# A change to a kernel

A Trainium2 kernel in Tile. Each change is traced through the code before it is run; then its result is given, and at the end why.

## The inputs

From the reference program:

~~~python
D_MODEL = 1024
BATCH = 1
SEQ = 2048
DEPTH = 1
CHUNK = 64
Q_BLOCK = 128
N_MEM = 256
EPS = 1e-6
FOX_HEADS = 8
FOX_HEAD_DIM = 64
FOX_WIDTH = FOX_HEADS * FOX_HEAD_DIM
GDN_HEADS = 4
GDN_HEAD_DIM = 128
GDN_WIDTH = GDN_HEADS * GDN_HEAD_DIM
CONV_K = 4
MEM_HEADS = 4
MEM_HEAD_DIM = 128
MEM_WIDTH = MEM_HEADS * MEM_HEAD_DIM
N_BRANCH = 3
BRANCH_WIDTH = 512
IN_SIZES = (FOX_WIDTH, FOX_WIDTH, FOX_WIDTH, FOX_HEADS, FOX_WIDTH,
            GDN_WIDTH, GDN_WIDTH, GDN_WIDTH, GDN_HEADS, GDN_HEADS, GDN_WIDTH,
            MEM_WIDTH, MEM_WIDTH,
            N_BRANCH * D_MODEL)
N_IN = sum(IN_SIZES)
kernel_name = 'hybrid_fox_gdn_memory_gated_merge'
_drawn_inputs = setup_inputs
def setup_inputs(seed: int = 0) -> dict:
    key = jax.random.key(seed)
    ks = jax.random.split(key, 16)
    f32 = jnp.float32
    x = jax.random.normal(ks[0], (BATCH, SEQ, D_MODEL), f32)
    mem = jax.random.normal(ks[1], (BATCH, N_MEM, D_MODEL), f32)
    norm_g = 1.0 + 0.02 * jax.random.normal(ks[2], (DEPTH, D_MODEL), f32)
    w_in = jax.random.normal(ks[3], (DEPTH, D_MODEL, N_IN), f32) * (D_MODEL ** -0.5)
    b_fg = 1.0 + 3.0 * jax.random.uniform(ks[4], (DEPTH, FOX_HEADS), f32)
    b_merge = 0.02 * jax.random.normal(ks[5], (DEPTH, N_BRANCH * D_MODEL), f32)
    conv_w = jax.random.normal(ks[6], (DEPTH, CONV_K, 3 * GDN_WIDTH), f32) * (CONV_K ** -0.5)
    a_log = jnp.log(jax.random.uniform(ks[7], (DEPTH, GDN_HEADS), f32, 1.0, 16.0))
    dt0 = jnp.exp(jax.random.uniform(ks[8], (DEPTH, GDN_HEADS), f32,
                                     float(np.log(1e-3)), float(np.log(1e-1))))
    dt_bias = dt0 + jnp.log(-jnp.expm1(-dt0))
    gdn_norm_g = 1.0 + 0.02 * jax.random.normal(ks[9], (DEPTH, GDN_HEAD_DIM), f32)
    mem_norm_g = 1.0 + 0.02 * jax.random.normal(ks[10], (DEPTH, D_MODEL), f32)
    w_mem_kv = jax.random.normal(ks[11], (DEPTH, D_MODEL, 2 * MEM_WIDTH), f32) * (D_MODEL ** -0.5)
    w_branch = jax.random.normal(ks[12], (DEPTH, N_BRANCH, BRANCH_WIDTH, D_MODEL), f32) * (BRANCH_WIDTH ** -0.5)
    w_out = jax.random.normal(ks[13], (DEPTH, D_MODEL, D_MODEL), f32) * (0.5 * D_MODEL ** -0.5)
    final_norm_g = 1.0 + 0.02 * jax.random.normal(ks[14], (D_MODEL,), f32)
    return {'x': x, 'mem': mem, 'norm_g': norm_g, 'w_in': w_in, 'b_fg': b_fg,
            'b_merge': b_merge, 'conv_w': conv_w, 'a_log': a_log, 'dt_bias': dt_bias,
            'gdn_norm_g': gdn_norm_g, 'mem_norm_g': mem_norm_g, 'w_mem_kv': w_mem_kv,
            'w_branch': w_branch, 'w_out': w_out, 'final_norm_g': final_norm_g}
def setup_inputs(seed=0):
    import zlib
    import numpy as np
    out = dict(_drawn_inputs(seed))
    spreads = {}
    factors = {'mem': 3.612,
     'norm_g': 8.0,
     'b_merge': 21.69,
     'gdn_norm_g': 64.0,
     'mem_norm_g': 8.0,
     'w_mem_kv': 3.419,
     'final_norm_g': 8.257}
    for name, (base, spread) in spreads.items():
        noise = np.random.default_rng([zlib.crc32(name.encode()), seed]).standard_normal(out[name].shape)
        drawn = base * np.exp(spread * noise) if base else spread * noise
        out[name] = __import__('jax').numpy.asarray(drawn.astype(out[name].dtype))
    for name, factor in factors.items():
        out[name] = (out[name] * factor).astype(out[name].dtype)
    return out
~~~

## The kernel

This version passes the check below. Parts that the changes do not touch are left out, as marked.

~~~python
import collections
import heapq
import itertools
from contextlib import ExitStack
import concourse.bass as bass
import concourse.tile as tile
from concourse import mybir
from concourse.masks import make_identity
from concourse._compat import with_exitstack
F32 = mybir.dt.float32
F32R = mybir.dt.float32r
BF16 = mybir.dt.bfloat16
# ... lines 13 to 17 left out
P = 128
EPS = 1e-6
INF = float("inf")
class Plan:
# ... lines 22 to 34 left out
    def op(self, eng, dur, after=0.0):
# ... lines 36 to 38 left out
    def act(self, n, after=0.0):
        return self.op("act", 0.17 + 0.00085 * n, after)
    def dve(self, n, after=0.0):
        return self.op("dve", 0.15 + 0.00105 * n, after)
    def pool(self, n, after=0.0):
        return self.op("pool", 0.19 + 0.0022 * n, after)
    def dma(self, kb=0.0, after=0.0):
# ... lines 46 to 49 left out
    def add(self, gen, first=False):
        part = [gen, None]
        try:
            part[1] = next(gen)
        except StopIteration:
            return
        self.parts.insert(0 if first else len(self.parts), part)
    def run(self, last):
        last = [last, next(last)]
# ... lines 59 to 61 left out
        while self.parts or last or self.events:
            while self.events and self.events[0][0] <= self.pe:
                heapq.heappop(self.events)[2]()
            order = self.parts + ([last] if last else [])
            for part in order:
                if when(part) <= self.pe:
                    break
            else:
                self.pe = min([when(part) for part in order] + [e[0] for e in self.events[:1]], default=self.pe)
                if self.pe == INF:
# ... lines 72 to 76 left out
            except StopIteration:
                if part is last:
                    last = None
# ... lines 80 to 83 left out
        self.pl, self.left, self.asked = pl, n, collections.deque()
# ... lines 85 to 99 left out
        self.pl, self.q = pl, collections.deque()
# ... lines 101 to 104 left out
        while any(f is fn for f, _ in self.q):
# ... lines 106 to 109 left out
class Ring:
# ... lines 111 to 114 left out
    def take(self, name):
        k = self.i % len(self.free)
        self.i += 1
        self.free[k] = INF
# ... lines 119 to 122 left out
class Banks:
    class User:
# ... lines 125 to 129 left out
        def take(self, name):
# ... lines 131 to 134 left out
            b.free[k] = self.mine[k] = INF
# ... lines 136 to 148 left out
def tile_trunk(ctx, tc, x, mem, norm_g, w_in, w_v, w_lg, b_fg, b_mg, conv_w, a_log, dt_b,
               gdn_g, mem_g, w_kv, w_br, w_out, final_g, out):
    nc = tc.nc
    S, D = x.shape
    NM = mem.shape[0]
    KT = D // P
    NG = S // 512
# ... lines 156 to 158 left out
    pl = Plan()
    const = ctx.enter_context(tc.tile_pool(name="const", bufs=1))
    dram = ctx.enter_context(tc.tile_pool(name="dram", bufs=1, space=DRAM))
# ... lines 162 to 174 left out
    def move(dst, src, kb=0.0, after=0.0):
        nc.sync.dma_start(dst, src)
        return pl.dma(kb, after)
# ... lines 178 to 192 left out
    dzb = [dram.tile([P, 4, 512], F32, name=f"dzb{g}") for g in range(NG)]
# ... lines 194 to 214 left out
        after = pl.op("act", 1.6, after)
# ... lines 216 to 224 left out
    HA = list(range((NG + 1) // 2))
    HB = list(range((NG + 1) // 2, NG))
# ... lines 227 to 235 left out
    hready = [INF] * NG
    hhalf = [INF] * 2
# ... lines 238 to 306 left out
    def there(*cells):
        return lambda: max(c[2] if c else INF for c in cells)
# ... lines 309 to 499 left out
    mem_s = {"left": 4 * NG, "kv": 0, "q": 0, "pr": 0, "y": 0, "PT": 0, "nready": INF, "ready": INF}
# ... lines 501 to 504 left out
    def part_memory():
# ... lines 506 to 511 left out
        with tc.tile_pool(name="mn", bufs=1) as mn:
# ... lines 513 to 520 left out
            yield (lambda: 0.0 if mem_s["kv"] == 8 else INF), 0.0
        with tc.tile_pool(name="mm", bufs=2) as mp:
            mem_s.update(mp=mp, ready=pl.pe + 1.0)
            yield (lambda: 0.0 if mem_s["left"] == 0 else INF), 0.0
# ... lines 525 to 539 left out
        pt, kb = rc.take("ptkv")
# ... lines 541 to 555 left out
    def part_mem_attn(n, g, h, qh, ql, tq):
        mp, mkh, mkl, mvh, mvl = (mem_s[n] for n in ("mp", "mkh", "mkl", "mvh", "mvl"))
        yield (lambda: 0.0 if mem_s["pr"] == n and mem_s["y"] >= n - 1 else INF), 0.0
# ... lines 559 to 561 left out
        for t2 in range(2):
# ... lines 563 to 570 left out
            st = mp.tile([P, 4, 2], F32, tag="mst", name="mst")
            nc.vector.tensor_reduce(st[:, 0], psc, AX.X, ALU.max)
            nc.vector.tensor_scalar(st[:, 1], st[:, 0], -msc, None, ALU.mult)
            t1 = pl.op("dve", 0.8, pl.pe + pl.LAT)
            pr = mp.tile([P, 2, NM], F32, tag="pr", name="pr")
            for a in range(2):
                nc.scalar.activation(pr[:, a], psc[:, a], AF.Exp, bias=st[:, 1, a:a + 1], scale=msc,
                                     accum_out=st[:, 2, a:a + 1])
            t1 = pl.op("act", 1.0, t1)
            rc.done(kb, t1)
            nc.vector.reciprocal(st[:, 3], st[:, 2])
            for a in range(2):
                nc.vector.tensor_scalar(pr[:, a], pr[:, a], st[:, 3, a:a + 1], None, ALU.mult)
            prs.append((pr, pl.op("dve", 0.6, t1)))
        for t2 in range(2):
            pr, t1 = prs[t2]
            yield later(t1, rc.when, lambda: 0.0 if mem_s["PT"] == n else INF), 0.44
# ... lines 588 to 600 left out
        po, kb = rc.take("pom")
# ... lines 602 to 609 left out
        yield later(e - AHEAD, lambda: 0.0 if mem_s["y"] == n else INF), 0.0
# ... lines 611 to 620 left out
    def part_gdn_a():
        with tc.tile_pool(name="ga", bufs=2) as ga:
            nxt = {}
            def load_chunk(c):
                g, cc = divmod(c, 4)
                kqv = ga.tile([P, 12, P], F32, tag="kqv", name="kqv")
                move(kqv, dgq[g][:, cc], 768)
                Gb = ga.tile([P, 4, P], F32, tag="Gb", name="Gb")
                nxt[c] = kqv, Gb, move(Gb, dG[g][:, cc * P:(cc + 1) * P].partition_broadcast(P), 256) + 1.0
            for c in range(NCH):
                g, cc = divmod(c, 4)
                yield (lambda: 0.0 if ("conv", g) in done else INF), 0.0
# ... lines 633 to 720 left out
    v_s = {"left": KT // 2, "ready": INF, "done": False}
# ... lines 722 to 756 left out
    def part_gdn_inv():
        with tc.tile_pool(name="gi", bufs=1) as gi:
            load_wv(gi)
            NB = CPS * 16
            for s in range(NSET):
# ... lines 762 to 766 left out
                tmp = gi.tile([NB, 32, 32], F32, tag="tmp", name="tmp")
                for i in range(1, 32):
                    yield t1 - AHEAD, 0.0
                    nc.vector.tensor_tensor(tmp[:, 0:i, 0:i], E[:, 0:i, 0:i],
                                            E[:, 0:i, i].unsqueeze(1).to_broadcast([NB, i, i]), ALU.mult)
                    nc.vector.tensor_reduce(E[:, 0:i, i], tmp[:, 0:i, 0:i], AX.X, ALU.add, negate=True)
                    t1 = pl.op("dve", 0.5 + 0.0033 * i * i, t1 - pl.LAT)
                yield t1 - AHEAD, 0.0
                nc.vector.tensor_copy(tmp, E.rearrange("p j i -> p i j"))
# ... lines 776 to 778 left out
                t1 = move(dinv[s][:, 1], tmp.rearrange("p j i -> p (j i)"), 512)
            yield t1 + 1.0, 0.0
            yield (lambda: 0.0 if v_s["done"] else INF), 0.0
    def part_gdn_b():
        gbs = ExitStack()
        gb = gbs.enter_context(tc.tile_pool(name="gb", bufs=1))
        dd = gb.tile([P, 2, 4, P], F32, name="dd")
        nc.gpsimd.memset(dd, 0.0)
        St0 = gb.tile([P, 4, P], F32, tag="St", name="St0", bufs=2)
        nc.gpsimd.memset(St0, 0.0)
        inv = {}
        st = {"S": St0, "lev": 0, "chain": 0, "out": 0}
        def tmp(nm, tag, n):
            return gb.tile([P, 4, P], F32, tag=tag, name=nm, bufs=n)
        def levels():
            for c in range(NCH):
                s, c8 = divmod(c, CPS)
                yield (lambda: 0.0 if st["chain"] >= c - 1 else INF), 0.0
                U = tmp("U", "U", 2)
                move(U, dau[c][:, :, 0, :], 256)
                for b in range(4):
                    r0 = c8 * 16 + b * 4
                    for t in range(2):
                        t1 = move(dd[32 * b:32 * b + 32, t, :, 32 * b:32 * b + 32],
                                  dinv[s][r0:r0 + 4, t, :].rearrange("h (j i) -> j h i", i=32), 64)
                t1 += 4.0 if c == 0 else 1.0
                yield t1, 0.0
                U32 = tmp("U32", "lv", 2)
                nc.gpsimd.tensor_tensor(U32, U, m32.unsqueeze(1).to_broadcast([P, 4, P]), ALU.mult)
                t1 = pl.pool(512, t1)
                yield later(t1, rg.when), 0.88
                pB, kb = rg.take("pB")
                pB = four(pB)
                for h in range(4):
                    nc.tensor.matmul(pB[:, h], U32[:, h], dd[:, 1, h], start=True, stop=True)
                Bs = tmp("Bs", "lv", 2)
                nc.scalar.copy(Bs, pB)
                t1 = pl.act(512, pl.pe + pl.LAT)
                rg.done(kb, t1)
                yield later(t1, rg.when), 0.88
                pP, kb = rg.take("pP")
                pP = four(pP)
                for h in range(4):
                    nc.tensor.matmul(pP[:, h], Bs[:, h], dd[:, 0, h], start=True, stop=True)
                E = tmp("E", "E", 2)
                nc.vector.tensor_tensor(E, dd[:, 0], pP, ALU.subtract)
                t1 = pl.dve(512, pl.pe + pl.LAT)
                rg.done(kb, t1)
                yield later(t1, rg.when), 0.44
                pT, kb = rg.take("pT")
                pT = four(pT)
                for h in range(4):
                    nc.tensor.transpose(pT[0:64, h, 0:64], E[0:64, h, 0:64], ident[0:64, 0:64])
                ET = gb.tile([64, 4, 64], F32, tag="ET", name="ET")
                nc.scalar.copy(ET, pT[0:64, :, 0:64])
                t1 = pl.act(256, pl.pe + pl.LAT)
                rg.done(kb, t1)
                yield later(t1, rg.when), 0.88
                pB2, kb = rg.take("pB2")
                pB2 = four(pB2)
                for h in range(4):
                    nc.tensor.matmul(pB2[:, h, 0:64], U[0:64, h, :], ET[:, h], start=True, stop=True)
                B2 = gb.tile([P, 4, 64], F32, tag="B2", name="B2")
                nc.scalar.copy(B2[64:128], pB2[64:128, :, 0:64])
                t1 = pl.act(256, pl.pe + pl.LAT)
                rg.done(kb, t1)
                yield later(t1, rg.when), 0.88
                pE, kb = rg.take("pE")
                pE = four(pE)
                for h in range(4):
                    nc.tensor.matmul(pE[0:64, h, 0:64], B2[64:128, h], E[64:128, h, 64:128], start=True, stop=True)
                nc.vector.tensor_scalar(E[0:64, :, 64:128], pE[0:64, :, 0:64], -1.0, None, ALU.mult)
                t1 = pl.dve(256, pl.pe + pl.LAT)
                rg.done(kb, t1)
                inv[c] = (E, t1)
        def chain():
            yield pl.pe + 2.0, 0.0
            for c in range(NCH):
                g, cc = divmod(c, 4)
                yield (lambda: 0.0 if st["out"] >= c - 1 else INF), 0.0
                KQ = gb.tile([P, 8, P], F32, tag="KQ", name="KQ")
                move(KQ, dkq[c], 512)
                KV = gb.tile([P, 8, P], F32, tag="KV2", name="KV2")
                move(KV, dkv[c], 512)
                Aq = tmp("Aq", "Aq", 1)
                td = move(Aq, dau[c][:, :, 1, :], 256)
                zb = tmp("zb", "zb", 1)
                move(zb, dzb[g][:, :, cc * P:(cc + 1) * P], 256)
                St = st["S"]
                yield later(td, lambda: inv[c][1] - 1.5 if c in inv else INF, rc.when), 0.88
                E, te = inv[c]
                pZ, kb = rc.take("pZ")
                pZ = four(pZ)
                for h in range(4):
                    nc.tensor.matmul(pZ[:, h], KQ[:, h], St[:, h], start=True, stop=True)
                X = tmp("X", "ch", 3)
                nc.vector.tensor_tensor(X, KV[:, 4:8], pZ, ALU.subtract)
                t1 = pl.dve(512, pl.pe + pl.LAT)
                rc.done(kb, t1)
                Se = tmp("Se", "ch", 3)
                nc.gpsimd.tensor_tensor(Se, St, bc(EGL[:, c, :], P), ALU.mult)
                ts = pl.pool(512, pl.pe)
                yield later(t1, te, rc.when), 0.88
                pY, kb = rc.take("pY")
                pY = four(pY)
                for h in range(4):
                    nc.tensor.matmul(pY[:, h], E[:, h], X[:, h], start=True, stop=True)
                Y = tmp("Y", "ch", 3)
                nc.scalar.copy(Y, pY)
                t1 = pl.act(512, pl.pe + pl.LAT)
                rc.done(kb, t1)
                yield later(t1, rc.when), 0.88
                pS, kb = rc.take("pS")
                pS = four(pS)
                for h in range(4):
                    nc.tensor.matmul(pS[:, h], KV[:, h], Y[:, h], start=True, stop=True)
                Sn = tmp("Sn", "St", 2)
                nc.vector.tensor_tensor(Sn, Se, pS, ALU.add)
                t2 = pl.dve(512, max(pl.pe + pl.LAT, ts))
                rc.done(kb, t2)
                yield later(t1, rg.when), 1.75
                pO, kb = rg.take("pO")
                pO = four(pO)
                for h in range(4):
                    nc.tensor.matmul(pO[:, h], KQ[:, 4 + h], St[:, h], start=True, stop=False)
                    nc.tensor.matmul(pO[:, h], Aq[:, h], Y[:, h], start=False, stop=True)
                st["S"] = Sn
                st["chain"] = c + 1
                pl.add(tail(c, pO, kb, zb))
        def tail(c, pO, kb, zb):
            g, cc = divmod(c, 4)
            so = gb.tile([P, 4], F32, tag="so", name="so")
            jk = gb.tile([P, P], F32, tag="jk2", name="jk2")
            for h in range(4):
                nc.scalar.activation(jk, pO[:, h], AF.Square, accum_out=so[:, h:h + 1])
            t1 = pl.op("act", 1.9, pl.pe + pl.LAT)
            yield t1 - AHEAD, 0.0
            nc.vector.scalar_tensor_tensor(so, so, 1.0 / P, WQ[:, c, :], ALU.mult, ALU.add)
            t1 = pl.op("dve", 0.3, t1)
            ro = gb.tile([P, 4], F32, tag="ro", name="ro")
            t1 = yield from rsqrt(gb, ro, so, 4, "gb", t1)
            ob = tmp("ob", "ob", 1)
            nc.vector.tensor_tensor(ob, pO, bc(ro, P), ALU.mult)
            t1 = pl.dve(512, t1)
            rg.done(kb, t1)
            yield later(t1, rc.when), 0.44
            pR, kb = rc.take("pR")
            pR = four(pR)
            for h in range(4):
                nc.tensor.transpose(pR[:, h], ob[:, h], ident)
            nc.vector.scalar_tensor_tensor(zb, pR, gn_col, zb, ALU.mult, ALU.mult)
            e = pl.dve(512, pl.pe + pl.LAT)
            rc.done(kb, e)
            yield e - AHEAD, 0.0
            hi, lo = ob.bitcast(F32R), zb.bitcast(F32R)
            nc.scalar.copy(hi, zb)
            e = pl.act(512, e)
            nc.gpsimd.tensor_sub(lo, zb, ob)
            e = pl.pool(512, e)
            yield e, 0.0
            for i, v in enumerate((ob, zb)):
                move(dyb[g][:, :, i, cc * P:(cc + 1) * P], v, 256, e)
            st["out"] = c + 1
        pl.add(chain())
        pl.add(levels())
        yield (lambda: 0.0 if st["out"] == NCH else INF), 0.0
        gbs.close()
    def part_fox():
        yield (lambda: 0.0 if state["gates_a"] else INF), 0.0
        ps1.close()
        fs = ExitStack()
        psx = fs.enter_context(tc.tile_pool(name="psx", bufs=2, space=PSUM))
        ro, rq, banks = Ring(psx, "o", 1), Ring(psx, "q", 1), Banks(psx, "s", 4)
        rs, rp = banks.user(3), banks.user(3)
        LAG = 3
        fx = fs.enter_context(tc.tile_pool(name="fx", bufs=1))
        NK, NQ = 6, 4
        KA = [fx.tile([P, 512], F32R, name=f"KA{i}") for i in range(NK)]
        KB = [fx.tile([P, 512], F32R, name=f"KB{i}") for i in range(NK)]
        QA = [fx.tile([P, 512], F32R, name=f"QA{i}") for i in range(NQ)]
        QB = [fx.tile([P, 512], F32R, name=f"QB{i}") for i in range(NQ)]
        blk = fx.tile([P, 4, P], F32, name="blk")
        Vs = [fx.tile([P, 4, 192], F32R, name=f"Vs{i}") for i in range(NK)]
        ones = fx.tile([P, P], F32R, name="ones")
        mneg = fx.tile([P, 512], F32, name="mneg")
        nc.gpsimd.memset(mneg, 0.0)
        nc.gpsimd.affine_select(mneg[:, 384:512], mneg[:, 384:512], [[-1, P]], ALU.is_ge, -1e30, base=0,
                                channel_multiplier=1)
        mnegT = fx.tile([P, P], F32, name="mnegT")
        nc.gpsimd.memset(mnegT, 0.0)
        nc.gpsimd.affine_select(mnegT, mnegT, [[1, P]], ALU.is_ge, -1e30, base=0, channel_multiplier=-1)
        for i in range(NQ):
            nc.vector.memset(QA[i][64:128].bitcast(F32), 0.0)
            nc.vector.memset(QA[i][64:66].bitcast(F32), -1.0)
        for i in range(NK):
            nc.vector.memset(KA[i][64:128].bitcast(F32), 0.0)
            nc.vector.memset(KA[i][64:68].bitcast(F32), 1.0)
            nc.vector.memset(KA[i][96:100].bitcast(F32), -1.0)
            nc.gpsimd.memset(Vs[i][:, :, P:192].bitcast(F32), 2.0)
        nc.vector.memset(ones.bitcast(F32), 2.0)
        nc.gpsimd.memset(blk, 1.0)
        nc.gpsimd.affine_select(blk, blk, [[-1, 4], [0, P]], ALU.is_ge, 0.0, base=-96, channel_multiplier=1)
        nc.gpsimd.affine_select(blk, blk, [[1, 4], [0, P]], ALU.is_ge, 0.0, base=96, channel_multiplier=-1)
        mts = [fx.tile([P, 100], F32R, name=f"mt{i}") for i in range(2)]
        for i in range(2):
            nc.vector.memset(mts[i].bitcast(F32), 0.0)
        kready, vready, qready, mready = {}, {}, {}, {}
        st = {"s": 0, "pv": 0, "L": 0, "gate": 0}
        NU = 8 * NG
        def kv(h, g):
            return (NG * h + g) % NK
        def free(h, g):
            i = NG * h + g - NK
            return 0 if i < 0 else NG * (i // NG + 1)
        def prep():
            for h in range(8):
                hp, hj = divmod(h, 2)
                r = slice(64 * hj, 64 * hj + 64)
                for g in range(NG):
                    yield (lambda: 0.0 if st["s"] >= free(h, g) else INF), 0.0
# ... lines 999 to 1003 left out
                    yield (lambda: 0.0 if st["pv"] >= free(h, g) else INF), 0.0
# ... lines 1005 to 1016 left out
        def maxima():
            load_q(0)
            load_q(1)
            for n in range(NU):
# ... lines 1021 to 1023 left out
                for ck in range(G + 1):
                    for j in range(4):
                        w = 512 if ck < G else (j + 1) * P
                        yield later(qready[n], lambda: kready.get((h, ck), INF), rs.when), max(0.11, 0.000455 * w)
# ... lines 1028 to 1047 left out
                if n + 2 < NU:
                    yield (lambda: 0.0 if st["s"] >= n + 3 - NQ else INF), 0.0
                    load_q(n + 2)
        z_feed = Feed(pl, 2)
        def sums(n, oS, acc, ta):
# ... lines 1053 to 1055 left out
            yield (lambda: ta if st["L"] == n else INF), 0.0
# ... lines 1057 to 1067 left out
            st["L"] = n + 1
# ... lines 1069 to 1112 left out
                plo = fx.tile([P, 512], F32R, tag="pl", name="plo", bufs=LAG + 1)
# ... lines 1114 to 1118 left out
        def values():
            for n in range(NU):
# ... lines 1121 to 1124 left out
                yield (lambda: mready.get(n, INF) if st["L"] >= n - 2 and st["gate"] >= n - 1 else INF), 0.0
# ... lines 1126 to 1131 left out
                def add(t, c0, w, ph, t1):
                    def f():
                        if t:
                            nc.gpsimd.tensor_add(acc[:, c0:512], acc[:, c0:512], ph[:, 0:w].bitcast(F32))
                        else:
                            nc.gpsimd.tensor_copy(acc, ph.bitcast(F32))
                        fill["ta"] = pl.pool(w, t1)
                    pl.at(t1 - 0.4, f)
                for t in range(NT + LAG):
                    if t < NT:
# ... lines 1142 to 1160 left out
                        if t == NT - 1:
                            st["s"] = n + 1
                    if t >= LAG:
# ... lines 1164 to 1168 left out
                        yield later(lambda: item[5] if len(item) > 4 else INF,
                                    lambda: vready.get((h, item[0] // 4), INF)), 2 * max(0.11, 0.000455 * item[2])
# ... lines 1171 to 1174 left out
                yield (lambda: 0.0 if n < OB or n - OB in stored else INF), 0.0
# ... lines 1176 to 1186 left out
                st["pv"] = n + 1
                if n < NU - LAST:
                    pl.at(tl + 1.0, lambda n=n, oS=oS: move(dL[n][0:1], oS[64:65], 2))
                def gate(oT=oT, za=za, e=e):
                    nc.gpsimd.tensor_mul(oT, oT, za)
                    pl.pool(512, e)
                    st["gate"] += 1
# ... lines 1194 to 1199 left out
        yield (lambda: 0.0 if state["pv"] == NU else INF), 0.0
# ... lines 1201 to 1237 left out
    def in_job(j, evac, groups=None, **kw):
        groups = range(NG) if groups is None else groups
        return Job(w_in[j if j < 8 else j - 4], f"in{j}_{list(groups)[0]}", groups, hx, evac, **kw)
    def dense():
# ... lines 1242 to 1275 left out
        mr = lambda g: mem_s["ready"] if mem_s["q"] - mem_s["PT"] < 2 else INF
# ... lines 1277 to 1279 left out
        jobs += [in_job(28 + i, ev_silu(dzb, i)) for i in range(4)]
# ... lines 1281 to 1385 left out
        def fox_at(n):
            return lambda: 0.0 if state["pv"] >= n else INF
        ya = {}
        adone = [False] * (NG + 1)
        def load_ya():
            for g in range(NG):
                yield (lambda: 0.0 if (adone[g - 2] if g > 1 else not g or adone[-1]) else INF), 0.0
# ... lines 1393 to 1415 left out
        yield (lambda: 0.0 if state["fox"] else INF), 0.0
# ... lines 1417 to 1443 left out
        def new_merged(u):
            merged[u] = [f3.tile([P, KT, 256], F32R, tag=t, name=t, bufs=2) for t in ("mh", "ml")] + [0.0]
        def branch_half(u):
            g, v = divmod(u, 2)
            cs = slice(256 * v, 256 * v + 256)
            for k in range(4):
                yield (lambda: 0.0 if (g, k) in ya else INF), 0.0
            new_merged(u)
            for d in range(0, 8, 2):
                yield ra.when, 0.0
                if todo:
                    load_pair(*todo.popleft())
                for _ in range(min(2, len(wo_left))):
                    load_wo(wo_left.popleft())
                    if not wo_left:
                        move(fg, final_g.partition_broadcast(P), 512)
                gt, pp = pairs.popleft()
                ps, kb = ra.take("pba")
                ps = ps.rearrange("p (a n) -> p a n", a=2)
                for a in range(2):
                    for k in range(4):
                        yield there(W[0, d + a], ya[g, k]), 0.36
                        wh, wl, _ = W[0, d + a]
                        yh, yl, _ = ya[g, k]
                        nc.tensor.matmul(ps[:, a], wh[:, k, :], yh[:, cs], start=(k == 0), stop=False)
                        nc.tensor.matmul(ps[:, a], wh[:, k, :], yl[:, cs], start=False, stop=False)
                        nc.tensor.matmul(ps[:, a], wl[:, k, :], yh[:, cs], start=False, stop=(k == 3))
                gt, e, w = gated(ps, (gt, pp))
                ra.done(kb, e)
                halves(u, d, 2, gt, w)
            adone[g], adone[-1] = v == 1, True
        tiles = {"on": 0, "done": 0}
        def finish(row, xt, s2, e):
            yield e - AHEAD, 0.0
            ss = f3.tile([P, 1], F32, tag="ss3", name="ss3", bufs=2)
            nc.vector.tensor_tensor(ss, s2[:, 0:1], s2[:, 1:2], ALU.add)
            nc.vector.tensor_scalar(ss, ss, 1.0 / D, EPS, ALU.mult, ALU.add)
            rs = f3.tile([P, 1], F32, tag="rs3", name="rs3", bufs=2)
            e = yield from rsqrt(f3, rs, ss, 1, "f3", pl.op("dve", 0.4, e))
            for hf in range(2):
                cs = slice(hf * 512, (hf + 1) * 512)
                nc.vector.scalar_tensor_tensor(xt[:, cs], xt[:, cs], rs, fg[:, cs], ALU.mult, ALU.mult)
                e = pl.dve(512, e)
                yield e - AHEAD, 0.0
                move(out[row:row + P, cs], xt[:, cs], 256, e)
            tiles["done"] += 1
        def out_half(u):
            mh, ml, tm = merged.pop(u)
            for t in range(2):
                row = u * 256 + t * P
                n = tiles["on"]
                yield (lambda: 0.0 if tiles["done"] >= n - 1 else INF), 0.0
                tiles["on"] += 1
                xt = f3.tile([P, D], F32, tag="x3", name="x3", bufs=2)
                move(xt, x[row:row + P, :], 512)
                ts = slice(t * P, (t + 1) * P)
                jk = None
                s2 = f3.tile([P, 2], F32, tag="s23", name="s23", bufs=2)
                for hf in range(2):
                    cs = slice(hf * 512, (hf + 1) * 512)
                    yield later(tm, ro.when), 0.0
                    ps, kb = ro.take("pout")
                    for k in range(KT):
                        yield (lambda: wo.get(k, INF)), 0.68
                        nc.tensor.matmul(ps, mh[:, k, ts], woh[:, k, cs], start=(k == 0), stop=False)
                        nc.tensor.matmul(ps, mh[:, k, ts], wol[:, k, cs], start=False, stop=False)
                        nc.tensor.matmul(ps, ml[:, k, ts], woh[:, k, cs], start=False, stop=(k == KT - 1))
                    nc.vector.tensor_tensor(xt[:, cs], xt[:, cs], ps, ALU.add)
                    e = pl.dve(512, pl.pe + pl.LAT)
                    ro.done(kb, e)
                    if jk is None:
                        jk = f3.tile([P, D], F32, tag="ld3", name="jk3", bufs=2)
                    nc.scalar.activation(jk[:, cs], xt[:, cs], AF.Square, accum_out=s2[:, hf:hf + 1])
                    e = pl.act(512, e)
                pl.add(finish(row, xt, s2, e), True)
        for u in range(2 * NG):
            yield from branch_half(u)
            if u:
                yield from out_half(u - 1)
        yield from out_half(2 * NG - 1)
# ... lines 1524 to 1529 stand in the diff
    w = np.asarray(i["w_in"])[0]
    wd = np.concatenate([w[:, 0:1024], w[:, 1544:3592], w[:, 3600:]], axis=1)
    wl = np.concatenate([w[:, 1536:1544], w[:, 3592:3600]], axis=1)
    def chunks(m):
        k, n = m.shape
        return c(m.reshape(k // P, P, n // P, P).transpose(2, 1, 0, 3))
    wb = np.asarray(i["w_branch"])[0]
    return {
        "x": c(np.asarray(i["x"])[0]),
        "mem": c(np.asarray(i["mem"])[0]),
        "norm_g": c(np.asarray(i["norm_g"])[0]),
        "w_in": chunks(wd),
        "w_v": c(w[:, 1024:1536].reshape(8, P, 512).transpose(1, 0, 2)),
        "w_lg": c(wl.reshape(8, P, 16).transpose(1, 0, 2)),
        "b_fg": c(np.asarray(i["b_fg"]).reshape(8, 1)),
        "b_mg": c(np.asarray(i["b_merge"]).reshape(24, P).T),
        "conv_w": c(np.asarray(i["conv_w"])[0].reshape(4, 12, P).transpose(2, 1, 0)),
        "a_log": c(np.asarray(i["a_log"]).reshape(4, 1)),
        "dt_b": c(np.asarray(i["dt_bias"]).reshape(4, 1)),
        "gdn_g": c(np.asarray(i["gdn_norm_g"]).reshape(P, 1)),
        "mem_g": c(np.asarray(i["mem_norm_g"])[0]),
        "w_kv": chunks(np.asarray(i["w_mem_kv"])[0]),
        "w_br": c(np.stack([chunks(wb[n]) for n in range(3)])),
        "w_out": c(np.asarray(i["w_out"])[0].reshape(8, P, 1024)),
        "final_g": c(np.asarray(i["final_norm_g"])),
    }
def kernel(**inputs):
    import concourse.bacc as bacc
    from concourse.bass_utils import run_bass_kernel_spmd
    nc = bacc.Bacc("TRN2", target_bir_lowering=False, num_devices=1)
    arrays, args = {}, []
    for name, a in _layout(inputs).items():
        arrays[f"in_{name}"] = a
        args.append(nc.dram_tensor(f"in_{name}", a.shape, mybir.dt.from_np(a.dtype), kind="ExternalInput").ap())
    S, D = arrays["in_x"].shape
    args.append(nc.dram_tensor("out_0", (S, D), F32, kind="ExternalOutput").ap())
    with tile.TileContext(nc) as tc:
        tile_trunk(tc, *args)
    r = run_bass_kernel_spmd(nc, [arrays], core_ids=[0])
    return r.results[0]["out_0"].reshape(1, S, D)
~~~

## The check

Each version is built for the chip and then run in the instruction-level simulator with its race detector on. The run must end, and the outputs must be finite and agree with the reference within bounds. A version can fail by a data race, a semaphore race, a deadlock, NaN or inf, wrong values, a read of memory that it has not written, or a refusal by the build. The simulator fills memory that was never written with NaN and refuses most reads of bytes that still belong to an earlier tile. Tile gives a tile its slot at its first write; tiles of one tag take their slots in the order in which the code first writes them, while other ready work may be reordered; a deadlock over slots is found when the kernel is built.

## Change 1, to the kernel above

~~~diff
--- before.py
+++ after.py
@@ -1524,6 +1524,12 @@
         bs.close()
     pl.add(part_side())
     pl.run(dense())
+    before = {}
+    for i in list(nc.cur_bb.bb.instructions):
+        if i.engine in before:
+            tc.add_manual_dep(i, before[i.engine].name, mybir.DependencyInfo(
+                mybir.DependencyClass.NoSync, mybir.DependencyReason.DATA), reason="order")
+        before[i.engine] = i
 def _layout(i):
     import numpy as np
     c = np.ascontiguousarray
~~~

### Trace

1. The diff has one hunk, after `pl.run(dense())`. It walks `nc.cur_bb.bb.instructions` and, for each instruction with an earlier one on the same `i.engine`, calls `tc.add_manual_dep(i, before[i.engine].name, ...)` with class `NoSync`, reason `DATA`. It touches no buffer, bank, semaphore, tag, shape or index. It alters only the order in which traced instructions may be scheduled, per engine.

2. Direction of the edge. Does `i` follow `before[i.engine]`, or the reverse? The first argument is the later instruction and the second names the earlier one. An issue-behind helper of the same framework likewise draws its edge to the anchor from the instructions traced after it. So each instruction is scheduled after its traced predecessor on its engine. All these edges point backwards in the trace, as data edges do, so the two sets alone form no cycle.

3. Data hazards. `NoSync` adds no wait and removes none; waits derived from tile accesses stay as they were. No new engine operand appears, so operand legality and space do not change. No race or wrong value follows from the edges themselves.

4. Slots are another kind of dependency. A tile's first write needs a free slot, and that slot is freed after every accessor of the older tile. Does the trace ever write a new tile before the last access of the tile whose slot it needs? While other ready work may be reordered, that is harmless as long as the last access does not depend, directly or through other work, on the new write. With each engine pinned to trace order, it can close a cycle.

5. `levels()`: `U` and `E` have 2 slots, and the guard is `st["chain"] >= c - 1`. For c=2, chain must be at least 1, so chunk 0's reads of `E` and `U` are traced. Tag `lv` alternates U32 and Bs inside one generator, each read before the second next one is written. `KQ`, `KV2` and `Aq` have 1 slot, and chain reads them within its own trip; chunk c's matmuls precede trip c+1's loads. Those close.

6. `zb` has 1 slot: `zb = tmp("zb", "zb", 1)`, first written by `move(zb, dzb[g][...], 256)`, which is `nc.sync.dma_start`. Its last accesses lie in another generator, `tail(c, pO, kb, zb)`: the vector `scalar_tensor_tensor(zb, pR, ...)`, the scalar copy, the `tensor_sub`, and `move(dyb[g][...], v, 256, e)` for `v` in `(ob, zb)`, again on sync. Which comes first in the trace, the load of chunk 1's zb or the store of chunk 0's?

7. First trip, c=0: after the pO matmuls, `pl.add(tail(0, ...))` runs `next(gen)`, which traces only the four Square activations and stops at `yield t1 - AHEAD`. The tail is appended at the end of `parts`. Chain then enters c=1 and yields `0.0 if st["out"] >= c - 1`. With `st["out"]` = 0 and c - 1 = 0, it is ready immediately.

8. The run loop scans `order = self.parts + ...` and breaks on the first part whose time has come. Chain was added earlier than tail 0, so it stands before it; when both are ready, chain is picked first. Thus the loads for c=1, including zb(1), are traced before tail(0) passes its first yield. For c=2 the guard asks only `out >= 1`, so tail(1) may still be open there as well. In general the guard covers tail c-2, while one slot would need tail c-1.

9. Following the pinned order on sync: the load of zb(1) stands before the dyb store that reads zb(0). The load needs the only `zb` slot, held by zb(0) until that store is scheduled. The store, through the new chain of sync edges, is scheduled after the load. Each needs the other. Without the hunk, sync could take the tail's store first and the load afterwards, so this tag caused no stall.

10. Could another path release zb(0)? Its store is an accessor in every trip, and both transfers go through `move`, which has no choice of queue. No second slot exists. The cycle does not depend on timing.

11. The order within memory attention (`pr`, `mst`) depends partly on lines left out; it is not needed for the finding.

12. Forecast: the slot cycle on `zb` is met when the schedule is formed at build, before any simulation, and on every schedule the new edges permit. No race, NaN or value fault can come earlier. The residual doubt is whether the listed block holds all traced instructions at that point. The expected result is a deadlock.

Verdict before the run: it deadlocks (chance of passing: 6 in 100).

### Result

The version deadlocked.

~~~text
DeadlockException: Deadlock detected!
Tile zb_9505 (needed by I-9506, InstDMACopy from kernel.py::176) is waiting for a slot of tag 'zb' (without tag= or offset=, a tile's tag is its name) of pool 'gb' (bufs=1); all of that tag's slots are held by zb_9301.
If the tiles on a line above must be live at the same time, raise bufs= for their tag or give some of them another tag.
  line 1572, in kernel: with tile.TileContext(nc) as tc:
~~~

## Trying a fix

Steps 6 to 9 found it: `zb_9505`, loaded by `I-9506`, waits for the one `zb` slot of pool `gb`, held by `zb_9301`, the preceding tile. The load must be traced after the previous tail's stores; placing it late needs no second slot.

~~~diff
--- before.py
+++ after.py
@@ -863,6 +863,4 @@
                 Aq = tmp("Aq", "Aq", 1)
                 td = move(Aq, dau[c][:, :, 1, :], 256)
-                zb = tmp("zb", "zb", 1)
-                move(zb, dzb[g][:, :, cc * P:(cc + 1) * P], 256)
                 St = st["S"]
                 yield later(td, lambda: inv[c][1] - 1.5 if c in inv else INF, rc.when), 0.88
@@ -897,5 +895,7 @@
                 t2 = pl.dve(512, max(pl.pe + pl.LAT, ts))
                 rc.done(kb, t2)
-                yield later(t1, rg.when), 1.75
+                yield later(t1, rg.when, lambda: 0.0 if st["out"] >= c else INF), 1.75
+                zb = tmp("zb", "zb", 1)
+                move(zb, dzb[g][:, :, cc * P:(cc + 1) * P], 256)
                 pO, kb = rg.take("pO")
                 pO = four(pO)
~~~

With `st["out"] >= c`, both stores of tail c-1 are traced before the load of zb(c), so the sync edges agree with the slot's release. Tails become serial, which also covers `so`, `jk2`, `ro` and `ob`. The tail needs an `rc` bank, not the waiting chain, and no space is added. The risks are the planner's shifted order and a similar slot cycle in left-out code, such as memory attention, which this first deadlock may have hidden. Chance of passing: 66 in 100.

The patched version passed the check.

The pass confirms that tracing the zb load behind `st["out"] >= c` ends the slot cycle with every pin kept; the patched version was not run on a chip. The patch cures the fault and gives up the early zb load and any overlap of adjacent tails in the trace. The "must" in the cause holds for one slot only. The cover claimed for `so`, `jk2`, `ro` and `ob` was not tested alone.

## Why change 1 failed

A tile's slot is freed only after all accessors of the tile. Under pinned order, an access that shares a queue with the first write of the next tile in that slot therefore has to be traced before that write. Across queues a cycle can also close, through the other dependencies. The rule comes from Tile's slot release, and the message shows the wait that it produces. The same lines stand in the passing kernel, where sync was free to take the store first.

On a chip. The build stops while the instructions are being ordered, so no program exists and nothing reaches a chip.

The trace in hindsight. The forecast was right. Steps 6 to 9 decided it, and they hold: one `zb` slot, a load and a store both on sync, and a guard that lets `tail(c - 1)` be open.

Step 2 argued the edge direction from a sibling helper; the reported tag fits that direction. Step 8 rests on a run loop partly left out, and the result agrees with its pick order. The message gives tile ids but no chunk number, so that the first trip is the one that stalled stays likely. Step 11 left memory attention undecided; the pass of the patched version, with all pins in place, shows that no slot deadlock remained there in its order.

To carry over. When a change pins each engine to trace order, check for every tag with few slots that the last access of the old tile is traced before the first write of the tile that needs its slot, above all where the two stand in different generators and share a queue.
